# A change to a kernel

A Trainium2 kernel in raw Bass. Each change is traced through the code before it is run; then its result is given, and at the end why.

## The inputs

From the reference program:

~~~python
D_MODEL = 1024
BATCH = 1
SEQ = 1024
DEPTH = 1
DEC_BATCH = 8
DEC_SEQ = 8
PAST_LEN = 8192
PAGE_SIZE = 128
RW_HEAD = 64
RW_HEADS = D_MODEL // 128
RW_DIM = RW_HEADS * RW_HEAD
RW_DECAY_LORA = 64
RW_A_LORA = 64
RW_GATE_LORA = 128
RW_LN_EPS = 64e-5
RW_COLS = 3 * RW_DIM + RW_DECAY_LORA + RW_A_LORA + RW_GATE_LORA
SSM_DIM = D_MODEL
SSM_HEAD = 64
SSM_HEADS = SSM_DIM // SSM_HEAD
SSM_GROUPS = 2
SSM_STATE = 128
SSM_CONV = 4
SSM_CHUNK = 128
SSM_CONV_DIM = SSM_DIM + 2 * SSM_GROUPS * SSM_STATE
SSM_COLS = SSM_DIM + SSM_CONV_DIM + SSM_HEADS
GATE_COLS = 2 * D_MODEL
IN_COLS = RW_COLS + SSM_COLS + GATE_COLS
PEER_HEADS = 8
PEER_NKEYS = 128
PEER_EXPERTS = PEER_NKEYS * PEER_NKEYS
PEER_TOPK = 16
PEER_DKEY = 256
PEER_BLOCK = 128
NORM_EPS = 1e-6
kernel_name = 'rwkv7_mamba2_peer_hybrid_step'
~~~

The reference program's inputs, by name, type and shape:

~~~text
x_prompt: float32 [1, 1024, 1024]
x_sample: float32 [8, 8, 1024]
c_prompt: float32 [1, 1024]
c_sample: float32 [8, 1024]
state_shift: float32 [1, 8, 1024]
state_wkv: float32 [1, 8, 8, 64, 64]
state_conv: float32 [1, 8, 3, 1536]
state_ssm: float32 [1, 8, 16, 64, 128]
w_ada: float32 [1, 1024, 6144]
b_ada: float32 [1, 6144]
norm1_g: float32 [1, 1024]
w_in: float32 [1, 1024, 6416]
rw_mu: float32 [1, 1792]
rw_w0: float32 [1, 512]
rw_w2: float32 [1, 64, 512]
rw_a0: float32 [1, 512]
rw_a2: float32 [1, 64, 512]
rw_g2: float32 [1, 128, 512]
rw_k_k: float32 [1, 512]
rw_k_a: float32 [1, 512]
rw_r_k: float32 [1, 8, 64]
rw_ln_w: float32 [1, 512]
rw_ln_b: float32 [1, 512]
ssm_conv_w: float32 [1, 4, 1536]
ssm_conv_b: float32 [1, 1536]
ssm_dt_bias: float32 [1, 16]
ssm_A_log: float32 [1, 16]
ssm_D: float32 [1, 16]
ssm_norm_w: float32 [1, 1024]
w_pa: float32 [1, 512, 1024]
w_pb: float32 [1, 1024, 1024]
w_out: float32 [1, 1024, 1024]
norm2_g: float32 [1, 1024]
peer_wq: float32 [1, 1024, 2048]
peer_keys: float32 [1, 8, 2, 128, 128]
peer_u: float32 [1, 16384, 1024]
peer_v: float32 [1, 16384, 1024]
final_g: float32 [1024]
w_ada_f: float32 [1024, 2048]
b_ada_f: float32 [2048]
~~~

## The kernel

This version passes the check below. Parts that the changes do not touch are left out, as marked.

~~~python
from contextlib import ExitStack
import numpy as np
import concourse.bass as bass
from concourse import mybir
F32 = mybir.dt.float32
F32R = mybir.dt.float32r
I32 = mybir.dt.int32
U32 = mybir.dt.uint32
ALU = mybir.AluOpType
ACT = mybir.ActivationFunctionType
AX = mybir.AxisListType
P = 128
D = 1024
KC = D // P
SEQ = 1024
NSEQ, DSEQ = 8, 8
T = SEQ + NSEQ * DSEQ
TX = 1 + SEQ + NSEQ * (DSEQ + 1)
TXE = TX + TX % 2
NCOND = 1 + NSEQ
# ... lines 21 to 32 left out
NCH = SEQ // CL
# ... lines 34 to 36 left out
PH, NK, TOPK = 8, 128, 16
# ... lines 38 to 48 left out
SH1, SC1, GT1, SH2, SC2, GT2, SHF, SCF = (8 * i for i in range(8))
# ... lines 50 to 60 left out
class Progress:
    def __init__(self, sem, *steps, lead=1):
        self.sem, self.steps, self.n, self.lead = sem, list(steps), len(steps), lead
        assert len(set(steps)) == len(steps), steps
        self.next = 0
    def inc(self, step):
        assert self.steps[self.next % self.n] == step, (self.steps[self.next % self.n], step)
        self.next += 1
        return self.sem, 1
    def done(self, step, rounds=0):
        return rounds * self.n + self.steps.index(step) + 1
    def credit(self, eng):
        eng.sem_inc(self.sem, self.n * self.lead)
    def now(self, step, r):
        return r * self.n + (self.n * self.lead + self.steps.index(step) + 1)
    def before(self, step, r):
        return self.earlier(step, 1, r)
    def earlier(self, step, m, r):
        return r * self.n + (self.steps.index(step) + 1 + self.n * (self.lead - m))
    def back(self, n, m, r):
        return self.now(self.steps[n - m], r) if n >= m else self.before(self.steps[n - m], r)
def col_tile(q, rows=COL_TILE):
    return slice(COL_TILE * q, COL_TILE * q + rows)
def bc(ap, shape):
    return ap.broadcast_to(shape)
# ... lines 86 to 92 left out
    def sem(self, name):
        self.sems.append(self.nc.alloc_semaphore(name=name))
        return self.sems[-1]
# ... lines 96 to 101 left out
    def twin(self, name, shape, at=None):
# ... lines 103 to 109 left out
def scale_gain(k, at, g, tiles=slice(0, 8)):
# ... lines 111 to 114 left out
def phase_start(k, pj, low_at):
# ... lines 116 to 118 left out
    with ExitStack() as ctx:
# ... lines 120 to 131 left out
        smp = xe[:, :, 1 + SEQ:TX].rearrange("p k (s t) -> p k s t", s=NSEQ)
# ... lines 133 to 165 left out
        with nc.Block() as block:
# ... lines 167 to 263 left out
            def _(pe):
                def group(g):
                    pe.wait_ge(s_w[g % 2], 16 * (g // 2 + 1))
                    if g >= 2:
                        pe.wait_ge(s_row, g - 1)
                    for j in range(0, KC, COL_TILES):
                        for q in range(COL_TILES):
                            mm = nc.tensor.matmul(ps[g % 2][col_tile(q), :], k.cT[:, j + q, :], w[g % 2][:, j + q, :],
                                                  start=j == 0, stop=j == KC - COL_TILES)
                    mm.then_inc(s_mm, 1)
                def turn(g):
                    pe.wait_ge(s_row, g + 1)
                    if g >= 2:
                        pe.wait_ge(s_mod, g - 1)
                    for m in range(4):
                        mm = nc.tensor.matmul(pst[g % 2][:, m * NCOND:(m + 1) * NCOND], row[g % 2][:, m * P:(m + 1) * P],
                                              k.fold[:, 0:NCOND], start=True, stop=True)
                    mm.then_inc(s_turn, 1)
# ... lines 282 to 382 left out
def predecessor_views(ext):
    smp = ext[:, 1 + SEQ:TX].rearrange("p (s t) -> p s t", s=NSEQ)
# ... lines 385 to 387 left out
def token_shift(dve, out, ext, mu, sub_done, wait_sub):
    for o, e in zip(out, ext):
        for ov, (prev, cur) in zip(token_views(o), predecessor_views(e)):
            last = dve.tensor_tensor(ov, prev, cur, ALU.subtract)
    last.then_inc(*sub_done)
    wait_sub()
    for o, e, m in zip(out, ext, mu):
        for ov, (_, cur) in zip(token_views(o), predecessor_views(e)):
            last = dve.scalar_tensor_tensor(out=ov, in0=ov, scalar=m, in1=cur, op0=ALU.mult, op1=ALU.add)
# ... lines 397 to 409 left out
        self.whole, self.size, self.at = whole, size, 0
# ... lines 411 to 451 left out
        def at(part):
            a, b = EXT_CHUNKS[part]
            return self.ps[0:cols, 4, 256 * parity:256 * parity + b - a] if part == 2 else self.ps[0:cols, 2 * parity + part, 0:b - a]
# ... lines 455 to 508 left out
def phase_inputs(k, pj):
    nc, io = k.nc, k.io
    with ExitStack() as ctx:
# ... lines 512 to 564 left out
        with nc.Block() as block:
# ... lines 566 to 601 left out
                sp.wait_ge(DV.sem, DV.now("outs", NPAIR - 1))
# ... lines 603 to 658 left out
            def _(act):
# ... lines 660 to 680 left out
                def conv_round(r, first=False):
                    for h in range(2):
                        m = 2 * r + h
                        smp = conv_sample_view(e[h])
# ... lines 685 to 722 left out
                def turn(r, last):
                    act.wait_ge(DV.sem, DV.before("bonus", r))
                    act.wait_ge(AC.sem, AC.before("rn", r))
                    act.wait_ge(s_st, 16 * NST * r + 16 * NST)
                    load(r)
                    def evac(j):
                        pj.evac(act, LOOP_A * r + (A_TILES + j), j % 2, (LOOP_A // 2) * r + (A_TILES + j) // 2)
                    evac(0)
                    act.wait_ge(PE.sem, PE.now("gate", r))
                    ac.activation(gate, pa[:, 0:T], ACT.Copy).then_inc(*AC.inc("gate"))
                    evac(1)
                    act.wait_ge(s_w, 32)
                    act.wait_ge(PE.sem, PE.now("zw", r))
                    act.wait_ge(DV.sem, DV.now("mix", r))
                    ac.activation(sw, pa[:, 0:T], ACT.Sigmoid, bias=rp[:, bass.ds(8 * r + RWP_W0, 1)]).then_inc(*AC.inc("sw"))
                    evac(2)
                    act.wait_ge(PE.sem, PE.now("za", r))
                    ac.activation(a, pa[:, 0:T], ACT.Sigmoid, bias=rp[:, bass.ds(8 * r + RWP_A0, 1)]).then_inc(*AC.inc("a"))
                    act.wait_ge(DV.sem, DV.now("cs", r))
                    ac.activation(lam, cs, ACT.Exp, scale=-c).then_inc(*AC.inc("lam"))
                    ac.activation(linv, cs, ACT.Exp, scale=c).then_inc(*AC.inc("linv"))
                    act.wait_ge(DV.sem, DV.now("csx", r))
                    ac.activation(lprev, lprev, ACT.Exp, scale=-c).then_inc(*AC.inc("lprev"))
                    evac(3)
                    act.wait_ge(DV.sem, DV.now("norm_floor", r))
                    ac.activation(rn, rn, ACT.Ln).then_inc(*AC.inc("ln"))
                    act.wait_ge(AC.sem, AC.now("ln", r))
                    ac.activation(rn, rn, ACT.Exp, scale=-0.5).then_inc(*AC.inc("rn"))
                    evac(4)
                    act.wait_ge(AC.sem, AC.now("gate", r))
                    act.dma_start(io["rw_gate"][r], gate).then_inc(s_st, 16)
                    act.wait_ge(DV.sem, DV.now("outs", r))
                    for n in range(2 if last else 0, 4):
                        store_chunks(act, r, n, o[n])
                    if not last:
                        store_chunks(act, r, 4, q[:, 2, :])
                    act.wait_ge(DV.sem, DV.now("bonus", r))
                    act.dma_start(io["rw_bonus"][r], bonus).then_inc(s_st, 16)
                    evac(5)
# ... lines 762 to 766 left out
            def _(dve):
# ... lines 768 to 820 left out
                with dve.Fori(0, NPAIR) as r:
# ... lines 822 to 860 left out
                    v.tensor_tensor(o[3], kp, linv, ALU.mult).then_inc(*DV.inc("outs"))
# ... lines 862 to 1039 left out
        after = lambda *steps: [f"{s}_0" for s in steps]
# ... lines 1041 to 1051 left out
        self.k, self.in5, self.S = k, right("in", [P, 5, NPAIR, CL]), right("state", [P, NSEQ, NPAIR, CL])
# ... lines 1053 to 1078 left out
def phase_rw_prompt(k, rws, ssd):
    nc, io = k.nc, k.io
    BANK_Y, BANK_S, BANK_MOD = 0, 1, 2
    with ExitStack() as ctx:
# ... lines 1083 to 1085 left out
        PS = Progress(k.sem("rwc_pe_state"), *each(["rhs", "u", "row", "y", "s", "turn"]))
        AS = Progress(k.sem("rwc_act_state"), *each(["u", "row", "y"]))
        DS = Progress(k.sem("rwc_dve_state"), *[f"{s}_{h}" for h in range(2) for s in ("rhs", "s_add", "s", "mod")])
        sb = lambda n, s: ctx.enter_context(nc.sbuf_tensor(f"rwc_{n}", s, F32))
        in5 = [k.first_chunk] + [sb(f"in{i}", [P, 5, NPAIR, CL]) for i in range(1, 4)]
        S = sb("state", [P, NPAIR, CL])
# ... lines 1092 to 1094 left out
        cond, fold = k.cT, k.fold
# ... lines 1096 to 1108 left out
        R = NCH // 2
# ... lines 1110 to 1124 left out
        with nc.Block() as block:
            @block.sync
            def _(sp):
# ... lines 1128 to 1136 left out
                for c in range(NCH):
# ... lines 1138 to 1147 left out
                    if c == NCH - 2:
                        sp.wait_ge(PS.sem, PS.done("y_0", R - 2))
# ... lines 1150 to 1158 left out
                sp.wait_ge(DS.sem, DS.done("s_1", R - 1))
# ... lines 1160 to 1166 left out
                for h in range(2):
                    sp.wait_ge(s_y[h], 16 * R)
# ... lines 1169 to 1175 left out
            def _(pe):
# ... lines 1177 to 1252 left out
                def sample_state_part():
# ... lines 1254 to 1268 left out
                    pe.wait_ge(DS.sem, DS.done("mod_1", R - 1))
# ... lines 1270 to 1279 left out
                    pe.wait_ge(AS.sem, AS.done("y_1", R - 1))
                    pe.wait_ge(DS.sem, DS.done("s_1", R - 1))
# ... lines 1282 to 1331 left out
            def _(dve):
# ... lines 1333 to 1359 left out
                def sample_inputs_masked():
# ... lines 1361 to 1363 left out
                    for i in range(0, 2 * NPAIR, n):
                        v.tensor_tensor(bs.kr[:, i:i + n, :, :], bc(src[:, i:i + n], [P, n, NSEQ, CL]),
                                        bc(k.seq_cols[:, :, :].unsqueeze(1), [P, n, NSEQ, CL]), ALU.mult).then_inc(bs.s_kr, 1)
                        yield
                def sample_state_part():
# ... lines 1369 to 1371 left out
                    dve.wait_ge(DS.sem, DS.done("mod_1", R - 1))
# ... lines 1373 to 1381 left out
                    def add(p_):
                        dve.wait_ge(s_pair, p_ + 1)
                        v.tensor_tensor(St[:, :, p_, :], b.ps[:, SBANK[p_], :].rearrange("p (s t) -> p s t", s=NSEQ),
                                        St[:, :, p_, :], ALU.add).then_inc(s_pair_add, 1)
# ... lines 1386 to 1407 left out
        mm = nc.tensor.matmul(out[col_tile(q), 0:n], ones, src[:, q * n:q * n + n], start=start, stop=stop)
# ... lines 1409 to 1411 left out
        mm = nc.tensor.matmul(center_ps[:, a:b], center[:, :], x[:, a:b], start=True, stop=True)
# ... lines 1413 to 1422 left out
        nc, at = k.nc, k.nc.sbuf_base
        over = lambda n, i: nc.alloc_sbuf_tensor_at(f"po_{n}", [P, T], dtype=F32, offset=at + 4 * T * i)
        self.k, self.at, self.center, self.ps = k, at, center, ps
# ... lines 1426 to 1434 left out
def phase_ssd_prompt(k, ssd, smp, oa, ob, d, z, S, ht):
    nc, io = k.nc, k.io
    with ExitStack() as ctx:
# ... lines 1438 to 1467 left out
        with nc.Block() as block:
# ... lines 1469 to 1572 left out
                    act.wait_ge(PF.sem, PF.done("bc", c))
# ... lines 1574 to 1596 left out
            def _(dve):
                v = nc.vector
                def front(c):
# ... lines 1600 to 1606 left out
                    v.tensor_tensor(xt[h][:, :, :], xv, bc(col[h][:, 0, :].unsqueeze(2), [P, SH, SD]), ALU.mult).then_inc(*DF.inc("x"))
                    dve.wait_ge(DF.sem, DF.done("x", c))
                    v.tensor_tensor(xd[h][:, :, :], xt[h][:, :, :], bc(col[h][:, 2, :].unsqueeze(2), [P, SH, SD]), ALU.mult).then_inc(*DF.inc("xd"))
                    v.tensor_copy(end[h][:, :], ce[h][:, :, SL - 1]).then_inc(*DF.inc("end"))
                    dve.wait_ge(DF.sem, DF.done("end", c))
                    for g in range(SG):
                        hh = slice(8 * g, 8 * g + 8)
                        last = v.tensor_tensor(ce[h][:, hh, :], ce[h][:, hh, :], bc(inx[c % 3][:, 10 + g:11 + g, :], [P, 8, SL]), ALU.mult)
                    last.then_inc(*DF.inc("ce"))
                    dve.wait_ge(AF.sem, AF.done("dec", c))
                    for g in range(SG):
                        hh = slice(8 * g, 8 * g + 8)
                        last = v.tensor_tensor(w[h][:, hh, :], w[h][:, hh, :], bc(cb[h][:, g:g + 1, :], [P, 8, SL]), ALU.mult)
                    last.then_inc(*DF.inc("w"))
                def back(c):
                    h = c % 2
                    dve.wait_ge(PB.sem, PB.done("y", c))
                    for i in range(KC):
                        last = v.scalar_tensor_tensor(out=ob[:, i, tok(c)], in0=inx[c % 3][:, i, :], scalar=d[:, i:i + 1], in1=yv[:, i, :],
# ... lines 1626 to 1629 left out
                    for g in range(SG):
                        sv = S[:, 8 * g:8 * g + 8, :]
                        last = v.tensor_tensor(sv, sv, ps[:, 3 + g, :].rearrange("p (h m) -> p h m", h=8), ALU.add)
# ... lines 1633 to 1642 left out
    (_, zp), (_, zs) = predecessor_views(k.io["proj"][Z0 + i])
# ... lines 1644 to 1649 left out
class SsdSampleInput:
# ... lines 1651 to 1658 left out
    def load(self, eng):
# ... lines 1660 to 1667 left out
        eng.dma_start(self.csb[:, :, :], bc(one_row, [P, SH, NSEQ * DSEQ])).then_inc(self.s_in, 16)
# ... lines 1669 to 1693 left out
def phase_ssd_samples_and_post(k, smp, oa, ob, d, z, S_prompt, mw, ht, ms):
    nc, io = k.nc, k.io
    L = NSEQ * DSEQ
    GT = KC // SG
    GH = SH // SG
# ... lines 1699 to 1703 left out
    with ExitStack() as ctx:
# ... lines 1705 to 1709 left out
        S = sb("state", [P, NSEQ, SH, SD])
# ... lines 1711 to 1769 left out
        with nc.Block() as block:
# ... lines 1771 to 1795 left out
            def _(pool):
# ... lines 1797 to 1807 left out
                for s in range(NSEQ):
                    g.tensor_tensor(S[:, s, :, :], S[:, s, :, :], bc(end[:, s, :].unsqueeze(2), [P, SH, SD]), ALU.mult).then_inc(s_dec, 1)
                ms.weights_low(pool)
            @block.tensor
            def _(pe):
# ... lines 1813 to 1839 left out
                def spread(of, read):
                    at(RS, RSTD_OF[of])
                    if read:
                        pe.wait_ge(*read)
                    if of.startswith("rw"):
                        for q, a, b in SPREAD_CHUNKS:
                            mm = nc.tensor.matmul(spread_ps[:, a:b], pick[:, q, :], rs[:, SLOT[of], a - q * QT:b - q * QT], start=True, stop=True)
                    else:
                        for q in range(COL_TILES):
                            mm = nc.tensor.matmul(spread_prompt[:, q * QP:q * QP + QP], pick[:, q, :], rs[:, SLOT[of], 0:QP], start=True, stop=True)
                    mm.then_inc(*SPR.inc(of))
                outs = [[(2 * pair + q, yv[part, pair // GT, pair % GT, :]) for q, part in enumerate(halves())] for pair in range(KC)]
                def heads_inside():
                    at(DV, "w")
                    for pair, out in enumerate(outs):
                        group = halves()[2 * pair // GH]
# ... lines 1856 to 1872 left out
                pe.wait_ge(smp.s_in, 80)
# ... lines 1874 to 1917 left out
            def _(act):
# ... lines 1919 to 1955 left out
                act.wait_ge(smp.s_in, 80)
# ... lines 1957 to 2001 left out
            def _(dve):
# ... lines 2003 to 2006 left out
                def gated(p_):
# ... lines 2008 to 2027 left out
                def scale_samples():
# ... lines 2029 to 2033 left out
                    v.tensor_tensor(ob_samples, ob_samples, bc(nw.unsqueeze(2), [P, KC, L]), ALU.mult).then_inc(*DV.inc("nw"))
# ... lines 2035 to 2044 left out
                v.tensor_tensor(xt[:, :, :], xv, bc(col[:, 0, :].unsqueeze(2), [P, GH, SD]), ALU.mult).then_inc(*DV.inc("x"))
# ... lines 2046 to 2049 left out
                v.tensor_tensor(w[:, :, :], csg[:, :, :], bc(col[:, 1, :].unsqueeze(2), [P, GH, L]), ALU.subtract).then_inc(*DV.inc("diff"))
# ... lines 2051 to 2054 left out
                v.tensor_copy(end[:, :, :], ce[:, :, DSEQ - 1:L:DSEQ].rearrange("p h s -> p s h")).then_inc(*DV.inc("end"))
                at(DV, "end")
                ce_groups = ce[:, :, :].rearrange("p (g h) l -> p g h l", g=SG)
                v.tensor_tensor(ce_groups, ce_groups, bc(inx[:, 10:12, :].unsqueeze(2), [P, SG, GH, L]), ALU.mult).then_inc(*DV.inc("ce"))
                at(DV, "x")
                v.tensor_tensor(xd[:, :, :], xt[:, :, :], bc(col[:, 2, :].unsqueeze(2), [P, GH, SD]), ALU.mult).then_inc(*DV.inc("xd"))
                at(AC, "dec")
                v.tensor_tensor(w[:, :, :], w[:, :, :], bc(cb[:, :].unsqueeze(1), [P, GH, L]), ALU.mult).then_inc(*DV.inc("w"))
# ... lines 2063 to 2091 left out
def phase_merge(k, oa, ob, x1, rounded, rstd, mw, ms):
# ... lines 2093 to 2095 left out
    with ExitStack() as ctx:
        sb = lambda n, s, dt=F32: ctx.enter_context(nc.sbuf_tensor(f"mg_{n}", s, dt))
        def both(n, s):
            return sb(n, s), k.twin(f"mg_{n}_rounded", s)
# ... lines 2100 to 2149 left out
        with nc.Block() as block:
# ... lines 2151 to 2314 left out
            def _(dve):
# ... lines 2316 to 2345 left out
                def scale(m):
                    a = k.mod[:, SC2 + m, :]
                    smp = token_views(x1[:, m, :])[1]
# ... lines 2349 to 2351 left out
                    v.tensor_tensor(smp, smp, bc(a[:, 1:NCOND].unsqueeze(2), [P, NSEQ, DSEQ]), ALU.mult).then_inc(s_a, 1)
# ... lines 2353 to 2362 left out
def add_gated(k, dve, x, y, tmp, gate_at, sem, base):
    v = k.nc.vector
    g = k.mod[:, gate_at, :]
    (xp, xs), (yp, ys), (_, ts) = token_views(x), token_views(y), token_views(tmp)
    if base:
        dve.wait_ge(sem, base)
    v.tensor_tensor(ts, ys, bc(g[:, 1:NCOND].unsqueeze(2), [P, NSEQ, DSEQ]), ALU.mult).then_inc(sem, 1)
# ... lines 2370 to 2374 left out
TD = T - TG
# ... lines 2376 to 2378 left out
def phase_scores(k, early, x1, rstd, xg, xd, val, idx):
    nc, io = k.nc, k.io
    NQ = 2 * PH
    with ExitStack() as ctx:
# ... lines 2383 to 2409 left out
        with nc.Block() as block:
# ... lines 2411 to 2440 left out
            def _(pe):
# ... lines 2442 to 2467 left out
                for i in range(2, NQ):
                    pe.wait_ge(s_wl, i + 1)
                    pe.wait_ge(s_qe, 1 if i == 2 else i)
                    passes = [(wt, low, kc) for kc in range(KC) for wt, low in ((wh, 0), (wh, 1), (wl, 0))]
# ... lines 2472 to 2541 left out
            def _(dve):
# ... lines 2543 to 2548 left out
                def scaled(kc):
                    b = k.mod[:, SH2 + kc, :]
                    smp = token_views(x1[:, kc, :])[1]
                    v.tensor_tensor(x1[:, kc, :], x1[:, kc, :], rstd[:, :], ALU.mult).then_inc(*NR.inc("scaled"))
                    dve.wait_ge(NR.sem, NR.done("scaled", kc))
                    v.tensor_tensor(smp, smp, bc(b[:, 1:NCOND].unsqueeze(2), [P, NSEQ, DSEQ]), ALU.add).then_inc(*NR.inc("samples"))
# ... lines 2555 to 2603 left out
NPAIRS = NK // 2
# ... lines 2605 to 2615 left out
def group_products(nc, out, wh, wl, x, a, b):
    passes = [(w, half, kc) for kc in range(KC) for w, half in ((wh, x[0]), (wh, x[1]), (wl, x[0]))]
    for n, (w, half, kc) in enumerate(passes):
        yield nc.tensor.matmul(out[:, 0:b - a], w[:, kc, :], half[:, kc, a:b], start=n == 0, stop=n == len(passes) - 1)
class EarlyGroups:
# ... lines 2621 to 2697 left out
        at = self.part(g, par)
        for mm in group_products(self.k.nc, self.ps[par], self.uh[at], self.ul[at], self.x, 0, TG):
# ... lines 2700 to 2702 left out
    def group(self, pe, g, par):
        for _ in self.products(pe, g, par):
            pass
# ... lines 2706 to 2712 left out
def phase_topk(k, early, val, idx, selT, where, gates):
# ... lines 2714 to 2716 left out
    with ExitStack() as ctx:
# ... lines 2718 to 2742 left out
        def select(v, j, jj, slot, n, DV, done, done_before):
# ... lines 2744 to 2748 left out
            v.tensor_tensor(cand[r, :, :].rearrange("p h (a b) -> p h a b", a=TOPK),
                            bc(vv[:, :, 0, :].unsqueeze(3), [n, PH, TOPK, TOPK]),
                            bc(vv[:, :, 1, :].unsqueeze(2), [n, PH, TOPK, TOPK]), ALU.add).then_inc(*DV.inc("cand"))
# ... lines 2752 to 2784 left out
            for side in range(2):
                v.tensor_tensor(eq[r, :, :], bc(abf[r, side, :].unsqueeze(2), [n, HK, TOPK]),
                                bc(iota_ps[r, :].unsqueeze(1), [n, HK, TOPK]), ALU.is_equal).then_inc(*DV.inc(f"eq{side}"))
                done(DV, f"eq{side}")
                for h in range(PH):
                    e_ = eq[r, TOPK * h:TOPK * h + TOPK, :]
                    last = v.tensor_tensor(e_, e_, bc(idh[:, h, side, :].unsqueeze(1), [n, TOPK, TOPK]), ALU.mult)
# ... lines 2792 to 2808 left out
            v.tensor_tensor(gate.rearrange("p (h a) -> p h a", h=PH), prob[r, :, :],
                            bc(ssum[r, :].unsqueeze(2), [n, PH, TOPK]), ALU.mult).then_inc(*DV.inc("gate"))
# ... lines 2811 to 2899 left out
def phase_spread(k, early, selT):
# ... lines 2901 to 2911 left out
    with ExitStack() as ctx:
# ... lines 2913 to 2943 left out
        def group(r, h, i):
            g = TOPK_EARLY + SG_ * h + i
            return EACH * r + g, g % ERING, EACH // ERING * r + g // ERING
# ... lines 2947 to 2950 left out
        with nc.Block() as block:
# ... lines 2952 to 2991 left out
            def _(dve):
# ... lines 2993 to 3001 left out
                def gated(out, c):
# ... lines 3003 to 3033 left out
            def _(pe):
                PE.credit(pe)
                def body(b, slot, r):
                    u_steps = (step for i in range(SG_) for step in early.products(pe, *group(r, slot, i)[:2]))
# ... lines 3038 to 3055 left out
            def _(act):
# ... lines 3057 to 3079 left out
                def body(b, slot, r):
                    for n in range(NB):
# ... lines 3082 to 3084 left out
                        if n in FINISHED:
                            early.gelu_then_high(act, *group(r, slot, FINISHED[n]))
# ... lines 3087 to 3094 left out
def phase_experts_and_final(k, first, x, where, gates, acc, acc_tok):
    nc, io = k.nc, k.io
    with ExitStack() as ctx:
# ... lines 3098 to 3121 left out
        jobs = [f"u{s}{c}" for s in range(2) for c in range(2)]
        outs = [f"d{n}" for n in range(KC)]
        PU = Progress(k.sem("ex_u_products"), *jobs)
        PV = Progress(k.sem("ex_v_products"), *outs)
        GE = Progress(k.sem("ex_gelu"), *jobs)
        UH = Progress(k.sem("ex_u_high"), "u0", "u1")
        VH = Progress(k.sem("ex_v_high"), "v0", "v1")
        WH = Progress(k.sem("ex_w_high"), "w0", "w1")
        UL = Progress(k.sem("ex_u_low"), "u0", "u1")
        VL = Progress(k.sem("ex_v_low"), "v0", "v1")
        MU = Progress(k.sem("ex_weighted"), "w0", "w1")
        WL = Progress(k.sem("ex_w_low"), "w0", "w1")
        AD = Progress(k.sem("ex_added"), *outs)
# ... lines 3135 to 3141 left out
        xf, at = over("x", [KC, T], rows_at)
        pick, at = over("pick", [COL_TILES, P], at)
        rs, at = over("rstd", [2, QD], at)
        assert at <= rows_end, (at, rows_end)
        sq, at = over("square", [KC, TD], k.squares_at)
        assert at <= k.squares_at + 6 * 4 * KC * P
        sums_ps, spread_ps = {"g": psa[1][:, 0:QG], "d": psa[1][:, 0:QD]}, {"g": psa[0][:, :], "d": flat(pso[2][:, :, :])[:, 0:TD]}
        Q, SPREAD = {"g": QG, "d": QD}, {"g": [(q, q * QG, q * QG + QG) for q in range(COL_TILES)],
                                         "d": [(0, 0, QD), (1, QD, 2 * QD), (2, 2 * QD, 3 * QD), (3, 3 * QD, dense), (3, dense, TD)]}
        s_xg = [k.sem(f"fin_x1_gathered{i}_loaded") for i in range(KC // 2)]
        s_xd = [k.sem(f"fin_x1_dense{i}_loaded") for i in range(KC // 2)]
        each_m = lambda name: [f"{name}{m}" for m in range(KC)]
# ... lines 3154 to 3165 stand in the diff
            first((0, 0, 0))
# ... lines 3167 to 3174 stand in the diff
            eng.wait_ge(k.s_weights_stored[1], 16 * (WEIGHT_PIECES * (NTB // 2) + 1))
            first.all_stored(eng)
        with nc.Block() as block:
            @block.sync
            def _(sp):
                def load_u(r):
# ... lines 3181 to 3183 left out
                def load_v(r):
                    for s in range(2):
                        sp.wait_ge(VL.sem, VL.now(f"v{s}", r - 1))
                        sp.dma_start(vt[s][:, :], io["v"][2 * r + s]).then_inc(s_v[s], 16)
                def load_gates(r, first=False):
                    for s in range(2):
# ... lines 3190 to 3192 left out
                        sl = slice(grp, grp + 1) if isinstance(grp, int) else bass.ds(grp, 1)
# ... lines 3194 to 3201 left out
                with sp.Fori(1, NPAIRS - 1) as r:
# ... lines 3203 to 3206 left out
                for s_part, part in ((s_xg, slice(0, TG)), (s_xd, slice(TG, T))):
# ... lines 3208 to 3212 left out
                sp.wait_ge(FD.sem, FD.done("y_s"))
                sp.dma_start(io["y_out"][:, :, SEQ:T], xf[:, :, SEQ:T]).then_inc(s_st, 16)
                for m in range(KC):
                    S_ = FD if m % 2 else FA
# ... lines 3217 to 3220 left out
            def _(pool):
# ... lines 3222 to 3226 left out
                def turn(r, par):
                    pool.wait_ge(s_zero, one)
                    pool.reg_alu(one, one, 1, ALU.max)
                    pool.wait_ge(SX.sem, SX.earlier(f"x{NSLOT - 1}", 2, r))
                    nc.gpsimd.tensor_copy(here[par][:, :, :], where[:, :, bass.ds(SLOTS * r, SLOTS)]).then_inc(s_here, 1)
                    pool.wait_ge(s_here, r + 1)
                    pool.reg_alu(one, one, 1, ALU.max)
                    for i in range(NSLOT):
                        j, t = divmod(i, GTILES)
                        pool.wait_ge(SX.sem, SX.before(f"x{i}", r))
                        pool.reg_alu(one, one, 1, ALU.max)
                        pool.indirect_dma_start(rows[i][:, :], None, table, index(here[par][:, t, j:j + 1]),
                                                element_offset=ROW_RUNS[t][0]).then_inc(s_row[i], 16)
                with pool.Fori(0, NPAIRS // 2) as r:
                    for par in range(2):
                        turn(2 * r + par, par)
            @block.tensor
            def _(pe):
                def u_job(ug, j):
                    r, _, _ = ug
                    s, c = divmod(j, 2)
                    if c == 0:
                        pe.wait_ge(UL.sem, UL.now(f"u{s}", r))
                    pe.wait_ge(GE.sem, GE.back(j, 2, r))
# ... lines 3251 to 3270 stand in the diff
                            u_job(ug, n)
                        v_job(vg, n)
                at = at_of(pe)
                def turn(m):
                    if m == 0:
                        pe.wait_ge(SX.sem, SLOTS_DONE)
                        pe.wait_ge(GE.sem, GE.now("u11", LAST_R))
                    elif m >= 2:
                        at(FD, f"res_g{m - 2}")
                    for t in range(GTILES):
                        mm = nc.tensor.transpose(psa[m % 2][:, t * P:(t + 1) * P], acc_tok[:, t, m * P:(m + 1) * P], k.ident[:, :])
                    mm.then_inc(*FP.inc(f"turn{m}"))
# ... lines 3283 to 3288 left out
                def gathered_sums():
                    at(FD, f"res_g{KC - 1}")
                    for m in range(KC):
                        at(FA, f"square_g{m}")
                        mm = quarter_sums("g", m, range(COL_TILES))
                    mm.then_inc(*FP.inc("sum_g"))
# ... lines 3295 to 3299 left out
                    for m in range(KC):
                        mm = quarter_sums("d", m, (COL_TILES - 1,))
                    mm.then_inc(*FP.inc("sum_d"))
                def spread(i, g):
                    at(FA, f"rstd_{g}")
                    for q, lo, hi in SPREAD[g]:
# ... lines 3306 to 3322 stand in the diff
                PV.credit(pe)
                schedule(pe, lambda ug: [u_job(ug, j) for j in range(len(jobs))], both, closing)
            @block.scalar
            def _(act):
                copy = lambda out, in_: nc.scalar.activation(out, in_, ACT.Copy)
# ... lines 3328 to 3333 left out
                def gelu(r, s, c):
                    a, b = DENSE_CHUNKS[c]
                    act.wait_ge(PU.sem, PU.now(f"u{s}{c}", r))
                    if c == 0:
                        act.wait_ge(WL.sem, WL.before(f"w{s}", r))
# ... lines 3339 to 3342 left out
                def group(ug, more=True):
                    r, par, _ = ug
                    copy(gate[par][:, :, :], gates[:, :, bass.ds(SLOTS * r, SLOTS)]).then_inc(*GS.inc("all"))
                    for s in range(2):
                        gelu(r, s, 0)
                        v_high(r, par, s)
                        gelu(r, s, 1)
                        if more:
                            u_high(r + 1, s)
                        w_high(r, par, s)
                def first_group(ug):
                    r, par, _ = ug
# ... lines 3355 to 3366 left out
                    at(FP, f"sum_{g}")
                    nc.scalar.activation(part, sums, ACT.Ln, scale=1.0 / D, bias=k.const[:, 0:1]).then_inc(*FA.inc(f"ln_{g}"))
                def rstd(part, g):
                    at(FA, f"ln_{g}")
                    nc.scalar.activation(part, part, ACT.Exp, scale=-0.5).then_inc(*FA.inc(f"rstd_{g}"))
                def shifted(m, part, g):
# ... lines 3373 to 3379 stand in the diff
                        at(FD, f"res_g{m}")
                        nc.scalar.activation(sq[:, m, 0:TG], xf[:, m, 0:TG], ACT.Square).then_inc(*FA.inc(f"square_g{m}"))
                    ln(rs[:, 0, 0:QG], sums_ps["g"], "g")
                    rstd(rs[:, 0, 0:QG], "g")
# ... lines 3384 to 3390 stand in the diff
                    for m in range(KC):
                        shifted(m, slice(0, TG), "g")
                    for m in range(0, KC, 2):
                        shifted(m, slice(TG, SEQ), "d")
                for S_ in (GE, UH, VH, WH, GS):
                    S_.credit(act)
                for s in range(2):
                    act.sem_inc(*UH.inc(f"u{s}"))
                with_last = lambda ug, vg: group(ug, more=not isinstance(ug[0], int))
                schedule(act, first_group, with_last, closing)
            @block.vector
            def _(dve):
# ... lines 3403 to 3407 left out
                def v_low(r, par, s):
                    dve.wait_ge(VH.sem, VH.now(f"v{s}", r))
                    subtract(vl[s][par][:, :], vt[s][:, :], as_f32(vh[s][par][:, :])).then_inc(*VL.inc(f"v{s}"))
# ... lines 3411 to 3414 left out
                def w_low(r, par, s):
                    dve.wait_ge(WH.sem, WH.now(f"w{s}", r))
                    subtract(wl[s][par][:, :], w[s][:, :], as_f32(wh[s][par][:, :])).then_inc(*WL.inc(f"w{s}"))
                def add(vg, n):
                    if vg is None:
                        return
                    r, _, _ = vg
                    dve.wait_ge(PV.sem, PV.now(outs[n], r))
                    dve.wait_ge(AD.sem, AD.before(outs[n], r))
                    a_ = acc[:, n, :].rearrange("p (c t) -> p c t", c=2)
                    v.tensor_tensor(a_, pso[n % 3][:, :, 0:DHALF], a_, ALU.add).then_inc(*AD.inc(outs[n]))
# ... lines 3426 to 3441 left out
                def group(ug, vg, more=True):
                    r, par, number = ug
                    slots = iter(range(NSLOT))
                    def two_slots():
                        pair = [next(slots), next(slots)]
                        for i in pair:
                            slot_weight(r, par, i)
                        for i in pair:
                            slot(r, par, i)
                    two_slots()
                    add(vg, 0)
                    two_slots()
                    v_low(r, par, 0)
                    add(vg, 1)
                    weigh(r, 0)
                    two_slots()
                    w_low(r, par, 0)
                    if more:
                        u_low(r + 1, 0)
                    add(vg, 2)
                    v_low(r, par, 1)
                    weigh(r, 1)
                    add(vg, 3)
                    w_low(r, par, 1)
                    add(vg, 4)
                    two_slots()
                    for n in range(5, KC):
                        add(vg, n)
                    if more:
                        u_low(r + 1, 1)
                def first_group(ug):
                    r, par, number = ug
# ... lines 3474 to 3486 left out
                smp = lambda ap: ap.rearrange("p m (s t) -> p m s t", s=NSEQ)
                cond = lambda first: bc(k.mod[:, first:first + KC, 1:NCOND].unsqueeze(3), [P, KC, NSEQ, DSEQ])
                x_smp, acc_smp = xf[:, :, SEQ:T], acc[:, :, dense:TD]
                def gathered_residual(m):
                    if m % 2 == 0:
                        dve.wait_ge(s_xg[m // 2], 16)
                    at(FP, f"turn{m}")
                    v.scalar_tensor_tensor(out=xf[:, m, 0:TG], in0=psa[m % 2][:, :], scalar=k.mod[:, GT2 + m, 0:1],
                                           in1=xf[:, m, 0:TG], op0=ALU.mult, op1=ALU.add).then_inc(*FD.inc(f"res_g{m}"))
# ... lines 3496 to 3528 stand in the diff
                        v.tensor_tensor(xf[:, m, 0:TG], xf[:, m, 0:TG], spread_ps["g"], ALU.mult).then_inc(*FD.inc(f"norm_g{m}"))
                    scale_samples()
                    for m in range(0, KC, 2):
                        for i in (m + 1, m):
                            v.tensor_tensor(xf[:, i, TG:SEQ], xf[:, i, TG:SEQ], spread_ps["d"][:, 0:dense], ALU.mult).then_inc(*FD.inc(f"norm_d{i}"))
                        at(FD, f"norm_d{m + 1}")
                        a, b = k.mod[:, SCF + m + 1, :], k.mod[:, SHF + m + 1, :]
                        v.tensor_scalar(xf[:, m + 1, TG:SEQ], xf[:, m + 1, TG:SEQ], a[:, 0:1], b[:, 0:1], ALU.mult,
                                        ALU.add).then_inc(*FD.inc(f"y_d{m + 1}"))
                for S_ in (UL, VL, MU, WL, AD, WS, SX):
# ... lines 3539 to 3545 left out
                schedule(dve, first_group, lambda ug, vg: group(ug, vg, more=not isinstance(ug[0], int)), closing)
def program(nc, io):
    with ExitStack() as ctx:
# ... lines 3549 to 3555 left out
        k.par = k.lasting("par", [P, NPAR])
        k.mod = k.lasting("mod", [P, 64, NCOND])
# ... lines 3558 to 3563 left out
        with ExitStack() as until_merge:
# ... lines 3565 to 3576 left out
            k.shift_out = k.lasting("shift_out", [P, KC, NCOND])
# ... lines 3578 to 3601 left out
            mw, smp = FirstMergeWeights(k), SsdSampleInput(k)
            with nc.sbuf_tensor("ssd_z", [P, KC, T], F32) as z, nc.sbuf_tensor("sp_state", [P, SH, SD], F32) as S, \
                    nc.sbuf_tensor("po_center", [P, P], F32) as center, nc.psum_tensor("po_center_ps", [P, 3, 512], F32) as center_ps:
                ht = HeadTiles(k, center, center_ps)
                ms = FirstMergeSplits(k, oa, mw, ht.at)
                with first_ctx, ssd_ctx:
                    phase_ssd_prompt(k, ssd, smp, oa, ob, d, z, S, ht)
                k.retire(k.s_d, *k.s_z, *k.s_rw_in, *k.s_rw_y, mw.s_w, ms.s_high, smp.s_in)
                phase_ssd_samples_and_post(k, smp, oa, ob, d, z, S, mw, ht, ms)
# ... lines 3611 to 3613 left out
            x1 = until_scores.enter_context(nc.sbuf_tensor("x1_sb", [P, KC, T], F32, side="right"))
            x1_r = k.twin("x1_rounded", [P, KC, T], nc.sbuf_top)
            rstd = until_scores.enter_context(nc.sbuf_tensor("norm2_rstd", [P, T], F32, side="right"))
            phase_merge(k, oa, ob, x1, (oa_r, ob_r, x1_r, ms.xa), rstd, mw, ms)
# ... lines 3618 to 3724 left out
~~~

## The check

Each version is built for the chip and then run in the instruction-level simulator with its race detector on. The run must end, and the outputs must be finite and agree with the reference within bounds. A version can fail by a data race, a semaphore race, a deadlock, NaN or inf, wrong values, a read of memory that it has not written, or a refusal by the build. The simulator fills memory that was never written with NaN and refuses most reads of bytes that still belong to an earlier tile.

## Change 1, to the kernel above

~~~diff
--- before.py
+++ after.py
@@ -3154,12 +3154,14 @@
         FP = Progress(k.sem("fin_pe"), *each_m("turn"), "sum_g", "spread_g", "sum_d", "spread_d")
         FA = Progress(k.sem("fin_act"), "pick", *each_m("square_g"), "ln_g", "rstd_g", *each_m("square_d"), "square_s",
                       "ln_d", "rstd_d", *each_m("y_g"), *each_m("y_d")[0::2])
-        FD = Progress(k.sem("fin_dve"), *each_m("res_g"), *each_m("res_d")[0:KC - 1], "gated_s", "res_s", "res_d7", *each_m("norm_g"),
+        FD = Progress(k.sem("fin_dve"), *each_m("res_g"), *each_m("res_d")[0:5], "gated_s", "res_s", *each_m("res_d")[5:KC - 1],
+                      "gated_last", "res_last", "res_d7", *each_m("norm_g"),
                       "norm_s", "scale_s", "y_s", *[f"{n}{m + i}" for m in range(0, KC, 2) for i, n in ((1, "norm_d"), (0, "norm_d"), (1, "y_d"))])
         at_of = lambda eng: (lambda S_, step: eng.wait_ge(S_.sem, S_.done(step)))
         s_st = k.sem("fin_stored")
         R = NPAIRS // 2 - 1
         LAST_R = NPAIRS - 1
+        LAST_SUM = LAST_R - 1
         SLOTS_DONE = SX.now(f"x{NSLOT - 1}", LAST_R)
         LAST_IN_BANK = [max(n for n in range(KC) if n % 3 == i) for i in range(3)]
         def schedule(eng, first, both, last):
@@ -3167,8 +3169,7 @@
             with eng.Fori(0, R) as r:
                 both((2 * r + 1, 1, r), (2 * r, 0, r))
                 both((2 * r + 2, 0, r + 1), (2 * r + 1, 1, r))
-            both((NPAIRS - 1, 1, R), (NPAIRS - 2, 0, R))
-            last((NPAIRS - 1, 1, R))
+            last((NPAIRS - 1, 1, R), (NPAIRS - 2, 0, R))
         as_f32 = lambda ap: ap.bitcast(F32)
         def gates_and_rows_stored(eng):
             eng.wait_ge(k.s_weights_stored[0], 16 * (WEIGHT_PIECES * (NTB // 2 + 1) + 1))
@@ -3251,20 +3252,27 @@
                     for mm in group_products(nc, psa[c], uh[s], ul[s], x, *DENSE_CHUNKS[c]):
                         last = mm
                     last.then_inc(*PU.inc(jobs[j]))
-                def v_job(vg, n):
-                    r, par, _ = vg
-                    if n == 0:
-                        pe.wait_ge(VL.sem, VL.now("v1", r))
-                        pe.wait_ge(WL.sem, WL.now("w1", r))
+                def v_ready(vg):
+                    r, _, _ = vg
+                    pe.wait_ge(VL.sem, VL.now("v1", r))
+                    pe.wait_ge(WL.sem, WL.now("w1", r))
+                def v_bank(r, n):
                     free = AD.now(outs[n - 3], r) if n >= 3 else AD.before(outs[LAST_IN_BANK[n]], r)
                     pe.wait_ge(AD.sem, free)
+                def v_products(vg, n, opens=True, closes=True):
+                    _, par, _ = vg
                     ch = slice(n * P, (n + 1) * P)
                     passes = [(a_[s][par], b_[s][par]) for s in range(2) for a_, b_ in ((vh, wh), (vh, wl), (vl, wh))]
                     for i, (a_, b_) in enumerate(passes):
                         for c, (lo, hi) in enumerate(DENSE_CHUNKS):
                             mm = nc.tensor.matmul(pso[n % 3][:, c, 0:hi - lo], a_[:, ch], b_[:, lo:hi],
-                                                  start=i == 0, stop=i == len(passes) - 1)
-                    mm.then_inc(*PV.inc(outs[n]))
+                                                  start=opens and i == 0, stop=closes and i == len(passes) - 1)
+                    return mm
+                def v_job(vg, n):
+                    if n == 0:
+                        v_ready(vg)
+                    v_bank(vg[0], n)
+                    v_products(vg, n).then_inc(*PV.inc(outs[n]))
                 def both(ug, vg):
                     for n in range(KC):
                         if n < len(jobs):
@@ -3306,17 +3314,27 @@
                         from_ = lo - q * Q[g]
                         mm = nc.tensor.matmul(spread_ps[g][:, lo:hi], pick[:, q, :], rs[:, i, from_:from_ + hi - lo], start=True, stop=True)
                     mm.then_inc(*FP.inc(f"spread_{g}"))
-                def closing(vg):
-                    for n in range(4):
-                        v_job(vg, n)
-                        turn(2 * n)
-                        turn(2 * n + 1)
-                    v_job(vg, 4)
-                    gathered_sums()
-                    v_job(vg, 5)
-                    v_job(vg, 6)
-                    spread(0, "g")
-                    v_job(vg, 7)
+                def closing(ug, vg):
+                    v_ready(vg)
+                    for n in range(KC):
+                        if n < len(jobs):
+                            u_job(ug, n)
+                        if n < 3:
+                            v_bank(LAST_SUM, n)
+                            v_products(vg, n, closes=False)
+                    v_ready(ug)
+                    for n in range(KC):
+                        if n >= 3:
+                            v_bank(LAST_SUM, n)
+                            v_products(vg, n, closes=False)
+                        v_products(ug, n, opens=False).then_inc(*PV.inc(outs[n]))
+                        if 1 <= n <= 4:
+                            turn(2 * n - 2)
+                            turn(2 * n - 1)
+                        elif n == 5:
+                            gathered_sums()
+                        elif n == 6:
+                            spread(0, "g")
                     dense_sums()
                     spread(1, "d")
                 PU.credit(pe)
@@ -3373,7 +3391,8 @@
                     a, b = k.mod[:, SCF + m, :], k.mod[:, SHF + m, :]
                     at(FD, f"norm_{g}{m}")
                     nc.scalar.activation(xf[:, m, part], xf[:, m, part], ACT.Identity, scale=a[:, 0:1], bias=b[:, 0:1]).then_inc(*FA.inc(f"y_{g}{m}"))
-                def closing(vg):
+                def closing(ug, vg):
+                    group(ug, more=False)
                     act.wait_ge(SX.sem, SLOTS_DONE)
                     copy(pick[:, :, :], bc(k.ident[:, 0:P:COL_TILE].unsqueeze(2), [P, COL_TILES, P])).then_inc(*FA.inc("pick"))
                     for m in range(KC):
@@ -3384,7 +3403,7 @@
                     for m in range(KC):
                         at(FD, f"res_d{m}")
                         nc.scalar.activation(sq[:, m, 0:dense], xf[:, m, TG:SEQ], ACT.Square).then_inc(*FA.inc(f"square_d{m}"))
-                    at(FD, "res_s")
+                    at(FD, "res_last")
                     nc.scalar.activation(sq[:, :, dense:TD], xf[:, :, SEQ:T], ACT.Square).then_inc(*FA.inc("square_s"))
                     ln(rs[:, 1, :], sums_ps["d"], "d")
                     rstd(rs[:, 1, :], "d")
@@ -3496,33 +3515,42 @@
                 def dense_residual(m):
                     if m % 2 == 0:
                         dve.wait_ge(s_xd[m // 2], 16)
-                    dve.wait_ge(AD.sem, AD.now(outs[m], LAST_R))
+                    dve.wait_ge(AD.sem, AD.now(outs[m], LAST_SUM))
                     v.scalar_tensor_tensor(out=xf[:, m, TG:SEQ], in0=acc[:, m, 0:dense], scalar=k.mod[:, GT2 + m, 0:1],
                                            in1=xf[:, m, TG:SEQ], op0=ALU.mult, op1=ALU.add).then_inc(*FD.inc(f"res_d{m}"))
-                def samples_residual():
-                    dve.wait_ge(AD.sem, AD.now(outs[KC - 1], LAST_R))
-                    v.tensor_tensor(smp(acc_smp), smp(acc_smp), cond(GT2), ALU.mult).then_inc(*FD.inc("gated_s"))
-                    at(FD, "gated_s")
-                    v.tensor_tensor(x_smp, x_smp, acc_smp, ALU.add).then_inc(*FD.inc("res_s"))
+                def samples_residual(ms, gated, done):
+                    dve.wait_ge(AD.sem, AD.now(outs[ms.stop - 1], LAST_SUM))
+                    n = ms.stop - ms.start
+                    gate_ = bc(k.mod[:, GT2 + ms.start:GT2 + ms.stop, 1:NCOND].unsqueeze(3), [P, n, NSEQ, DSEQ])
+                    v.tensor_tensor(smp(acc_smp[:, ms]), smp(acc_smp[:, ms]), gate_, ALU.mult).then_inc(*FD.inc(gated))
+                    at(FD, gated)
+                    v.tensor_tensor(x_smp[:, ms], x_smp[:, ms], acc_smp[:, ms], ALU.add).then_inc(*FD.inc(done))
                 def scale_samples():
-                    at(FD, "res_s")
+                    at(FD, "res_last")
                     at(FP, "spread_d")
                     v.tensor_tensor(x_smp, x_smp, bc(spread_ps["d"][:, dense:TD].unsqueeze(1), [P, KC, T - SEQ]), ALU.mult).then_inc(*FD.inc("norm_s"))
                     at(FD, "norm_s")
                     v.tensor_tensor(smp(x_smp), smp(x_smp), cond(SCF), ALU.mult).then_inc(*FD.inc("scale_s"))
                     at(FD, "scale_s")
                     v.tensor_tensor(smp(x_smp), smp(x_smp), cond(SHF), ALU.add).then_inc(*FD.inc("y_s"))
-                def closing(vg):
-                    for n in range(4):
+                def closing(ug, vg):
+                    group(ug, None, more=False)
+                    for n in range(5):
                         add(vg, n)
-                        gathered_residual(2 * n)
-                        gathered_residual(2 * n + 1)
-                    for n in range(4, KC):
-                        add(vg, n)
-                        dense_residual(2 * (n - 4))
-                        if n < KC - 1:
-                            dense_residual(2 * (n - 4) + 1)
-                    samples_residual()
+                        if n:
+                            gathered_residual(2 * n - 2)
+                            gathered_residual(2 * n - 1)
+                    add(vg, 5)
+                    for m in range(3):
+                        dense_residual(m)
+                    add(vg, 6)
+                    dense_residual(3)
+                    dense_residual(4)
+                    samples_residual(slice(0, KC - 1), "gated_s", "res_s")
+                    add(vg, 7)
+                    dense_residual(5)
+                    dense_residual(6)
+                    samples_residual(slice(KC - 1, KC), "gated_last", "res_last")
                     dense_residual(KC - 1)
                     at(FP, "spread_g")
                     for m in range(KC):
~~~

### Trace

1. The hunks, in order.
 - FD's steps are reordered: res_d0..4, gated_s, res_s, res_d5, res_d6, gated_last, res_last, res_d7. LAST_SUM = LAST_R - 1 is new.
 - `schedule` drops the last `both` and calls `last((63,1,31),(62,0,31))`.
 - PE: `v_job` is split into `v_ready`, `v_bank` and `v_products` with opens/closes (banks pso[n % 3]; semaphores PV, AD).
 - PE `closing` runs U of group 63 beside V of groups 62 and 63, summed in pso.
 - ACT `closing` first calls `group(ug, more=False)`; square_s waits for res_last.
 - DVE: the residual waits move to LAST_SUM, `samples_residual` takes a slice `ms`, and `closing` is reordered (xf, acc, s_xd, AD, FD).

2. Group numbers. NPAIRS = 64, so R = 31, LAST_R = 63 and LAST_SUM = 62. The loop trip r = 0 does U 1 / V 0 and U 2 / V 1. Trip 15 does U 31 / V 30 and U 32 / V 31. Trip 30 does U 61 / V 60 and U 62 / V 61. V 62 and V 63 remain, and U 63 remains. `closing` has ug = 63 with par 1 and vg = 62 with par 0. Nothing is missed.

3. PV values. The credit is 8, and rounds 0..61 add 496, giving 504. `closing` adds 8, one per output, for 512. `add(vg, n)` waits for PV.now(outs[n], 62) = 62*8 + 8 + n + 1 = 505 + n. PE increments after both groups' products for n, so the add sees the complete sum. The AD increments use the same round, and AD.now(outs[n], 62) is 505 + n. Step names come in order outs[0..7], so the assertion in `inc` holds.

4. Do the PSUM groups survive being held open? n = 0, 1, 2 open pso[0], pso[1], pso[2] with start at i == 0 in each c half. The U products between them go to psa[c], which are other tensors. Group 63 then adds with `start=opens and i == 0` false, so its products accumulate. For n = 3, `v_bank(62, 3)` waits for AD of outs[0], and only then does a new start clear bank pso[0]. For n = 5 the wait is AD of outs[2], and for n = 7 it is outs[4]. The Trainium skill's PSUM page says that a first_mm clears bits in its own bank only, so an open sum in another bank is untouched.

5. Is there a deadlock? PE needs VL/WL of round 62, made by DVE `group(62)` in trip 30, and UL u0/u1 of round 63, made by `u_low(r + 1, s)` there with more true. U 63 jobs feed ACT's gelu, and ACT's group feeds DVE's `group(ug, None)`, whose adds return at once. PE needs nothing from AD 62 until n = 3, which comes after `v_ready(ug)`. DVE then reaches add 0 after w_low and its slots. PE n = 3 needs add 0, which follows PV outs[0]. `turn(2)` waits for res_g0, which DVE does after add 1, and PE has already issued V 1. `turn(0)` and `turn(1)` come after n = 1, `turn(2)` and `turn(3)` after n = 2. DVE's add 2 needs PV of n = 2, which precedes turn(2). `turn(3)` waits for res_g1, which needs turn(1). The order closes without a cycle.

6. Buffers of par 0 (vh, vl, wh, wl of group 62) are read by PE up to n = 7. Their only later writer would be group 64, which does not exist. Group 63 writes par 1, whose last reader is V 61. In ACT's `group(63)`, `gelu` comes ahead of `v_high` and `w_high` and waits for PU of round 63, which PE raises after V 61.

7. psa reuse: `turn(0)` waits for SX and GE of u11 in round 63, the last reader of psa[1]; u10 is earlier on ACT. `gathered_sums` after n = 5 comes after turn(7), issued at n = 4, and waits for res_g7. spread_ps["d"] is pso[2]; its matmul waits for rstd_d, which follows square_s, res_last and so AD of outs[7]. That bank is free.

8. FD order against DVE's issue. n = 1..4 emits res_g0..7. Then res_d0, 1, 2 after add 5, then res_d3, res_d4, gated_s, res_s after add 6, then res_d5, res_d6, gated_last, res_last, res_d7. This equals the declared list.

9. Who loads the samples that the first `samples_residual` reads? `x_smp = xf[:, :, SEQ:T]`. The dense part is loaded by SP with `part` = slice(TG, T), which includes SEQ:T, under four semaphores `s_xd[i]`, i in range(KC // 2). The DMA lines 3208 to 3212 are left out, but `dense_residual` shows the pairing: `if m % 2 == 0: dve.wait_ge(s_xd[m // 2], 16)`, so s_xd[3] stands for channels 6 and 7.

10. Waits that DVE has made when it gets there. dense_residual(0) waits for s_xd[0], (2) for s_xd[1], (4) for s_xd[2]. These cover channels 0..5. Next is `samples_residual(slice(0, KC - 1), ...)`, slice(0, 7), whose add reads and writes `x_smp[:, ms]`, channels 0..6. Channel 6's sample columns belong to s_xd[3]. Its wait is in dense_residual(6), issued after add 7, later than this add. In the old text, samples_residual followed dense_residual(6), so that wait was already passed.

11. Could another wait give the order? The function itself waits for AD of outs[6] and FD gated_s. AD comes from DVE, and PV from PE, whose waits are VL, WL, AD, UL, GE, SX, FD, FA; none printed involves s_xd. ACT waits for FD steps, and dense squares follow res_d. The gathered loads s_xg cover only 0:TG. An earlier DMA's completion does not help: s_xd[2] at 16 says nothing about the fourth load. So the DMA write of xf[:, 6, SEQ:T] and DVE's in-place add are unordered.

12. Other places. The second call, slice(7, 8), follows dense_residual(6), so channel 7 is covered. The gating multiply touches only acc of channels 0..6 with AD of outs[6] waited, and add 7 touches channel 7. Operand shapes are [P, 7, 8, 8] on both sides. square_s waits for res_last, which is after res_s in FD. `scale_samples` waits likewise.

13. Weighing: accumulation, counts and cycle checks hold. The one fault is the missing order between the s_xd[3] load and the first samples add at channel 6. In time the load has probably landed, so values would likely be right, but the race detector looks for order and not luck. The forecast is a data race on xf in SBUF.

Verdict before the run: it fails with a data race (chance of passing: 6 in 100).

### Result

The version failed with a data race.

~~~text
RaceCondition: Single-core race (core 0)
READ(fin_x_24246) without proper synchronization with prior op WRITE(fin_x_24246) that updates fin_x1_dense3_loaded to 16, but this READ only waited on fin_x1_dense3_loaded >= 0. The prior op is SDMA packets on HWDGE queue of SP (qSPDynamicHW) engines 0,1,2,3,4,5,6,7,8,9,10,11,12,13,14,15 (#1246 on engine 0).
Prior Instruction I-24328 :  SP DMACopy out=[dt.float32@fin_x_24246_set+7040:[[8704, 128], [1088, 2], [1, 576]]] in=[dt.float32@x1_set+7040:[[8704, 128], [1088, 2], [1, 576]]] queue=qSPDynamicHW mode=Copy oob_is_err=True cce_op=AluOpType.bypass single_packet=False ant_dge_precooked=True  update:S[fin_x1_dense3_loaded]+=16
Current Instruction I-26316 : DVE TensorTensor wait:S[fin_dve]>=14 out=[dt.float32@fin_x_24246_set+1024:[[8704, 128], [1088, 7], [1, 64]]] in=[dt.float32@fin_x_24246_set+1024:[[8704, 128], [1088, 7], [1, 64]], dt.float32@acc_set+512:[[4608, 128], [576, 7], [1, 64]]] op=AluOpType.add  update:S[fin_dve]++1
~~~

## Trying a fix

Steps 10 and 11 found it: I-26316 is the `res_s` add over seven channels, after `gated_s` (`fin_dve` 14); I-24328 loads channels 6 and 7 under `fin_x1_dense3_loaded`. The repair must wait for that load before the add; inside `samples_residual`, both calls get it and the split stays.

~~~diff
--- before.py
+++ after.py
@@ -3520,4 +3520,5 @@
                                            in1=xf[:, m, TG:SEQ], op0=ALU.mult, op1=ALU.add).then_inc(*FD.inc(f"res_d{m}"))
                 def samples_residual(ms, gated, done):
+                    dve.wait_ge(s_xd[(ms.stop - 1) // 2], 16)
                     dve.wait_ge(AD.sem, AD.now(outs[ms.stop - 1], LAST_SUM))
                     n = ms.stop - ms.start
~~~

For stops 7 and 8 the index is 3, so both calls wait for `s_xd[3]` at 16; `dense_residual` of 0, 2 and 4 has waited for the other three loads. No step count changes. A deadlock would need the fourth load to wait for a later DVE step, which is unlikely, though its issuing lines are left out. A fault that the race hid, perhaps in reuse of the space under `sq`, is the larger risk. Chance of passing: 88 in 100.

The patched version passed the check.

The pass confirms that the missing wait was the fault and that the forecast's deadlock, a guess at left-out issuing lines, does not occur; the patched version was not run on a chip. The patch cures the race. It orders a little more than the race needs: the gating multiply, which neither reads nor writes `xf`, now also waits for the load. In the second call `dense_residual(6)` already covers it. Ending the first slice at `KC - 2` and starting the second there is another place to mend; that form was not run.

## Why change 1 failed

The rule that decides the case is in the Trainium skill's DMA page: a DMA's data is known to have landed only when its semaphore has the full count. Before the change `dense_residual(6)` ran ahead of `samples_residual()`, so its wait covered the add. On a chip the add could read stale bytes, or the load could overwrite the sum; harm is possible there, but it was not run.

The trace in hindsight. Step 10 decided it, and step 11 rightly found no other order. Recounted: PV reaches 504 and then 512, `add` waits for 505 + n, and the FD order of step 8 matches the declared list. Steps 9 and 11 rested on the left-out load lines; the message settles what the fourth load writes. The patched version keeps the open PSUM sums and the new counts, so the check finds no fault in them; on a chip they were not run.

To carry over. When a consumer is split or moved ahead of its neighbours, list for every channel it touches the load semaphore that covers it, and check that the engine has waited for that semaphore's full count before the new position, itself or through a step of another engine that came after such a wait, since the wait may sit in a neighbour that now comes later.
